# A change to a kernel

A Trainium2 kernel in raw Bass. Each change is traced through the code before it is run; then its result is given, and at the end why.

## The inputs

From the reference program:

~~~python
D_MODEL = 1024
BATCH = 1
SEQ = 256
DEPTH = 2
MIX_WIDTH = D_MODEL
HEAD_DIM = 64
DA_WIDTH = MIX_WIDTH // 2
DA_HEADS = DA_WIDTH // (2 * HEAD_DIM)
SB_WIDTH = MIX_WIDTH - DA_WIDTH
SB_HEADS = SB_WIDTH // HEAD_DIM
ROPE_DIM = HEAD_DIM // 4
ROPE_THETA = 500000.0
Q_BLOCK = 128
N_GROUPS = 4
EXPERTS_PER_GROUP = 8
N_EXPERTS = N_GROUPS * EXPERTS_PER_GROUP
TOP_K_IN_GROUP = 2
EXPERT_FF = D_MODEL // 4
RMS_EPS = 1e-6
PROJ_WIDTH = 3 * DA_WIDTH + 3 * SB_WIDTH
SPLITS = [DA_WIDTH, 2 * DA_WIDTH, 3 * DA_WIDTH, 3 * DA_WIDTH + SB_WIDTH, 3 * DA_WIDTH + 2 * SB_WIDTH]
kernel_name = 'hybrid_diffattn_stickbreak_hmoe'
_drawn_inputs = setup_inputs
def setup_inputs(seed: int = 0) -> dict:
    key = jax.random.key(seed)
    ks = jax.random.split(key, 20)
    L, D = DEPTH, D_MODEL
    f32 = jnp.float32
    def normal(k, shape, scale):
        return jax.random.normal(k, shape, f32) * scale
    def gain(k, shape):
        return 1.0 + 0.02 * jax.random.normal(k, shape, f32)
    return {
        'x': normal(ks[0], (BATCH, SEQ, D), 1.0),
        'norm1_g': gain(ks[1], (L, D)),
        'w_in': normal(ks[2], (L, D, PROJ_WIDTH), D ** -0.5),
        'q_norm_g': gain(ks[3], (L, HEAD_DIM)),
        'k_norm_g': gain(ks[4], (L, HEAD_DIM)),
        'lambda_q1': normal(ks[5], (L, HEAD_DIM), 0.1),
        'lambda_k1': normal(ks[6], (L, HEAD_DIM), 0.1),
        'lambda_q2': normal(ks[7], (L, HEAD_DIM), 0.1),
        'lambda_k2': normal(ks[8], (L, HEAD_DIM), 0.1),
        'da_out_g': gain(ks[9], (L, 2 * HEAD_DIM)),
        'sb_out_g': gain(ks[10], (L, HEAD_DIM)),
        'w_out': normal(ks[11], (L, MIX_WIDTH, D), MIX_WIDTH ** -0.5),
        'norm2_g': gain(ks[12], (L, D)),
        'w_router_group': normal(ks[13], (L, D, N_GROUPS), D ** -0.5),
        'b_router_group': normal(ks[14], (L, N_GROUPS), 0.01),
        'w_router_expert': normal(ks[15], (L, D, N_EXPERTS), D ** -0.5),
        'b_router_expert': normal(ks[16], (L, N_EXPERTS), 0.01),
        'w_gate': normal(ks[17], (L, N_EXPERTS, D, EXPERT_FF), D ** -0.5),
        'w_up': normal(ks[18], (L, N_EXPERTS, D, EXPERT_FF), D ** -0.5),
        'w_down': normal(ks[19], (L, N_EXPERTS, EXPERT_FF, D), EXPERT_FF ** -0.5),
    }
def setup_inputs(seed=0):
    import zlib
    import numpy as np
    out = dict(_drawn_inputs(seed))
    spreads = {}
    factors = {'da_out_g': 2.68,
     'b_router_group': 7.639,
     'b_router_expert': 9.212,
     'sb_out_g': 3.746,
     'norm2_g': 3.092}
    for name, (base, spread) in spreads.items():
        noise = np.random.default_rng([zlib.crc32(name.encode()), seed]).standard_normal(out[name].shape)
        drawn = base * np.exp(spread * noise) if base else spread * noise
        out[name] = jnp.asarray(drawn.astype(out[name].dtype))
    for name, factor in factors.items():
        out[name] = (out[name] * factor).astype(out[name].dtype)
    return out
~~~

## The kernel

This version passes the check below. Parts that the changes do not touch are left out, as marked.

~~~python
import math
from contextlib import ExitStack
import concourse.bass as bass
import numpy as np
from concourse import mybir
F32 = mybir.dt.float32
I32 = mybir.dt.int32
ALU = mybir.AluOpType
ACT = mybir.ActivationFunctionType
AX = mybir.AxisListType
P = 128
D = 1024
SEQ = 256
DEPTH = 2
TT = SEQ // P
KC = D // P
HD = 64
PAIRS = 4
HALF = D // 2
GROUPS, PER_GROUP, EXPERTS = 4, 8, 32
FF = D // 4
FC = FF // P
LANES = 4
SLOTS = P // LANES
ROUNDS = SEQ // SLOTS
SETS = EXPERTS // LANES
ROPE = HD // 8
# ... lines 28 to 30 left out
NEG = -1e30
# ... lines 32 to 55 stand in the diff
DAS_BANK = [(0, 1), (2, 3), (0, 1)]
# ... lines 57 to 61 left out
OP_BANK = [(2, 4), (3, 5)]
SC_BANK = [(4, 5), (6, 7)]
C_ID, C_GE, C_LT, C_ONE, C_MQ, C_MS, C_IOTA, C_REV, C_OFF, C_COS, C_SIN, C_END = np.cumsum(
# ... lines 65 to 83 left out
def decoder(nc, const, x, norm1_g, w_in, q_norm_g, k_norm_g, lambda_q1, lambda_k1, lambda_q2, lambda_k2,
            da_out_g, sb_out_g, w_out, norm2_g, w_router_group, b_router_group, w_router_expert,
            b_router_expert, w_gate, w_up, w_down, out):
    with ExitStack() as ctx:
        def sb(name, shape, dt=F32):
# ... lines 89 to 96 stand in the diff
        qkT = sb("qkT", [P, 4 * PAIRS * SEQ])
        cst = sb("cst", [P, C_END])
# ... lines 99 to 124 left out
        wgt = sb("wgt", [P, TT, EXPERTS + LANES])
        pos = sb("pos", [P, TT, EXPERTS + LANES])
        posg = sb("posg", [P, TT, LANES])
        wgg = sb("wgg", [P, TT, LANES])
        cntf = sb("cntf", [P, SETS])
        cnt = sb("cnt", [P, SETS], I32)
        ident = cst[:, C_ID:C_GE]
        tri_ge = cst[:, C_GE:C_LT]
        tri_lt = cst[:, C_LT:C_ONE]
        ones = cst[:, C_ONE:C_MQ]
# ... lines 135 to 144 stand in the diff
        sp = [xn[:, w // 2, (w % 2) * HALF:(w % 2 + 1) * HALF] for w in range(4)] + \
             [scratch[:, (12 + w) * HALF:(13 + w) * HALF] for w in range(2)]
# ... lines 147 to 150 left out
        at = [0]
# ... lines 152 to 154 left out
        hgT = take(KC * P).rearrange("p (k s) -> p k s", k=KC)
        y = take(D)
        eg, rg, tg = take(FF), take(FF), take(FF)
        act_sb = take(FF)
        actT = take(FF).rearrange("p (c s) -> p c s", c=FC)
        sel = take(TT * P).rearrange("p (t s) -> p t s", t=TT)
        selw = take(TT * P).rearrange("p (t s) -> p t s", t=TT)
        selwT2 = [take(TT * P).rearrange("p (t s) -> p t s", t=TT),
                  hTbuf[:, KC * P:KC * P + TT * P].rearrange("p (t s) -> p t s", t=TT)]
        hgT_more = hTbuf[:, 0:KC * P].rearrange("p (k s) -> p k s", k=KC)
# ... lines 165 to 185 stand in the diff
        da_ps, da_max, da_exp, da_mix = sem("da_ps"), sem("da_max"), sem("da_exp"), sem("da_mix")
        daT_ps, daT_out, o_ps = sem("daT_ps"), sem("daT_out"), sem("o_ps")
        sb_ps, sb_abs, sb_ln, sb_sp = sem("sb_ps"), sem("sb_abs"), sem("sb_ln"), sem("sb_sp")
        sb_cum, sb_arg, sb_a = sem("sb_cum"), sem("sb_arg"), sem("sb_a")
        o_sq, o_ss, o_r, o_ready = sem("o_sq"), sem("o_ss"), sem("o_r"), sem("o_ready")
        oT_ps, oT_d, oT_a = sem("oT_ps"), sem("oT_d"), sem("oT_a")
# ... lines 192 to 205 stand in the diff
            return v.unsqueeze(0).broadcast_to([P, n])
# ... lines 207 to 224 left out
        w_gate_e = w_gate.rearrange("l e (p k) f -> (l e) p (k f)", k=KC)
# ... lines 226 to 243 stand in the diff
                                eng.sem_inc(s, 1)
                with eng.Else():
# ... lines 246 to 251 stand in the diff
                    eng.sem_inc(s, MORE)
# ... lines 253 to 333 stand in the diff
        @block.gpsimd
        def _(pool):
            for l in range(1, DEPTH):
                pool.wait_ge(routed, l)
                nc.gpsimd.dma_start(g1T[:, :], gain1(l)).then_inc(g1_in[l], 16)
                for dst, src in gains(l):
                    nc.gpsimd.dma_start(dst, src).then_inc(gains_in[l], 16)
# ... lines 341 to 344 left out
        def _(act):
# ... lines 346 to 350 left out
            def norm(l, t):
# ... lines 352 to 354 left out
                act.drain().then_inc(norm_r, 1)
            def hT_half(n, t, gain):
                act.wait_ge(hT_ps, n * 2 * TT + 2 * t + 2)
                for k in range(4):
                    last = nc.scalar.activation(hT[:, 4 + k, t * P:(t + 1) * P], ps[2 * t + 1][:, k * P:(k + 1) * P],
                                                ACT.Copy, scale=gain[:, 4 + k:5 + k])
# ... lines 361 to 368 stand in the diff
                nc.scalar.activation(dst, ps[PROJ_BANK[i][t]][:, :], ACT.Copy, scale=rstd[:, t:t + 1]).then_inc(proj_out, 1)
# ... lines 370 to 401 left out
            def break_exp(l, w):
                act.wait_ge(sb_arg, l * 6 + SB_ORDER.index(w) + 1)
                nc.scalar.activation(zm[:, w, :], zm[:, w, :], ACT.Exp).then_inc(sb_a, 1)
            def oT_half(l, t):
                act.wait_ge(oT_ps, l * 4 + 2 * t + 2)
                nc.scalar.copy(hT[:, 4:8, t * P:(t + 1) * P],
                               ps[OT_BANK[t][1]][:, :].rearrange("p (k c) -> p k c", k=4)).then_inc(oT_a, 1)
# ... lines 409 to 428 stand in the diff
                    hT_half(2 * l, t, g1T)
# ... lines 430 to 482 left out
                act.wait_ge(rt_diff, 2 * l + 1)
# ... lines 484 to 498 stand in the diff
            gap = dve.drain
            def hT_half(n, t, gain):
                dve.wait_ge(hT_ps, n * 2 * TT + 2 * t + 1)
                V.tensor_tensor(hT[:, 0:4, t * P:(t + 1) * P], ps[2 * t][:, :].rearrange("p (k c) -> p k c", k=4),
                                gain[:, 0:4].unsqueeze(2).broadcast_to([P, 4, P]), ALU.mult).then_inc(hT_d, 1)
# ... lines 504 to 595 left out
            def select_slots(s, rank, sel):
# ... lines 597 to 600 left out
                gap().then_inc(s["sel_ready"], 1)
            def select_weights(s, weight, sel, selw):
                for t in range(TT):
                    V.tensor_tensor(selw[:, t, :].rearrange("p (j s) -> p j s", j=LANES),
                                    sel[:, t, :].rearrange("p (j s) -> p j s", j=LANES),
                                    weight[t].unsqueeze(2).broadcast_to(slots_shape), ALU.mult)
# ... lines 607 to 614 stand in the diff
                                    cst[:, bass.ds(r + C_OFF, 1)].unsqueeze(2).broadcast_to([P, TT, LANES]), ALU.subtract)
# ... lines 616 to 640 stand in the diff
            def into_x(s, n, done):
                for t in range(TT):
# ... lines 643 to 680 stand in the diff
            V.memset(pos[:, :, EXPERTS:], 0.0)
            V.memset(wgt[:, :, EXPERTS:], 0.0)
            for l in range(DEPTH):
# ... lines 684 to 718 left out
                for t in range(TT):
# ... lines 720 to 733 left out
                    gap().then_inc(o_ready, 1)
                    oT_half(l, t)
# ... lines 736 to 743 stand in the diff
                            hT_half(2 * l + 1, 0, g2T)
# ... lines 745 to 819 left out
                for t in range(TT):
                    V.scalar_tensor_tensor(wgt[:, t, 0:EXPERTS], oh2[:, t, :], rs[:, 6, t:t + 1], wgt[:, t, 0:EXPERTS],
# ... lines 822 to 831 stand in the diff
            MM, TR = nc.tensor.matmul, nc.tensor.transpose
            def transpose_x(t):
                for k in range(KC):
# ... lines 835 to 856 stand in the diff
                for t in range(TT):
                    proj_tile(l, i, t)
            def transpose_qk(l, i):
                if i < 2:
                    pe.wait_ge(qk_normed, l * 2 + i + 1)
                else:
                    pe.wait_ge(proj_out, l * 12 + 2 * i + 2)
# ... lines 864 to 909 left out
            def attend(l, t):
# ... lines 911 to 927 left out
                last.then_inc(o_ps, 1)
            def transpose_o(l, t):
                pe.wait_ge(o_ready, l * TT + t + 1)
# ... lines 931 to 933 left out
                        last.then_inc(oT_ps, 1)
# ... lines 935 to 945 stand in the diff
                pe.wait_ge(hT_d, (2 * l + 1) * TT + t + 1)
# ... lines 947 to 955 left out
            def ranks(l):
# ... lines 957 to 960 left out
                MM(ps[5][:, 2 * EXPERTS:3 * EXPERTS], ones, asg[:, TT, :], start=True, stop=True).then_inc(pos_ps, 1)
            def gather(s, n, sel=sel):
                pe.wait_ge(s["sel_ready"], n)
                for k in range(KC):
                    for t in range(TT):
# ... lines 966 to 995 stand in the diff
                            MM(ps[4 + h][j * SLOTS:(j + 1) * SLOTS, :], actT[:, c, j * SLOTS:(j + 1) * SLOTS],
# ... lines 997 to 1067 stand in the diff
            keep_clock(8, xn[:, 0, 0:P])
            pe.wait_ge(ident_in, 16)
            for l in range(DEPTH):
# ... lines 1071 to 1125 left out
                router(l, 1)
# ... lines 1127 to 1141 stand in the diff
def kernel(**inputs):
# ... lines 1143 to 1151 left out
~~~

## The check

Each version is built for the chip and then run in the instruction-level simulator with its race detector on. The run must end, and the outputs must be finite and agree with the reference within bounds. A version can fail by a data race, a semaphore race, a deadlock, NaN or inf, wrong values, a read of memory that it has not written, or a refusal by the build. The simulator fills memory that was never written with NaN and refuses most reads of bytes that still belong to an earlier tile. The race detector takes semaphore waits and drains, with what follows from them, as order. Queue order serves between TensorE's matmuls and transposes, except in the row-tile case below; on another engine it does not order a compute instruction's write after an earlier compute instruction's read, whatever the distance. It also counts as data races, when nothing orders them, two engines on one PSUM bank and 32-partition quadrant, reads included; two matmuls from different row tiles of one tiling mode into one bank and quadrant; and two Pool instructions in which different Q7 cores both read or both write the same 16 partitions, the cores being counted from each operand's start partition. A wait on an engine's compute instruction covers its earlier compute instructions. Most reads of SBUF or PSUM bytes last written under another tensor's name are refused, padding included.

## Change 1, to the kernel above

~~~diff
--- before.py
+++ after.py
@@ -32,24 +32,37 @@
 BIG = 64.0
 DA_Q, DA_K, DA_V, SB_Q, SB_K, SB_V = range(6)
 ORDER = [DA_Q, DA_K, SB_Q, SB_K, DA_V, SB_V]
-BLOCKS = len(ORDER) + 2
-SLOTS_W = 6
-SIDE = SLOTS_W
-SLOT = KC * HALF
-UNITS = BLOCKS + EXPERTS
-def block_slot(l, i):
-    a, b = ((0, 1), (4, 5)) if l % 2 == 0 else ((4, 5), (0, 1))
-    return (a + b + (2, 3) + a)[i]
+IN_BLOCKS = len(ORDER)
+SLOT = 2048
+PLAIN = 13
+SLOT_STAGE, SLOT_VALUES, SLOT_SCRATCH = 13, 14, 15
+SLOTS_W = 19
+PARTS = 3 * LANES
+GATE, UP, DOWN = range(3)
+GIVEN = [3, 4, 5, 6, 7, "stage", 8, 9, 10, 11, "values", "s16", "s17", "s18", "s15", 12, 13, 14, 15]
+SHARED = {"stage": SLOT_STAGE, "values": SLOT_VALUES, "s15": 15, "s16": 16, "s17": 17, "s18": 18}
+def plain(l, m):
+    return (m + 4 * l) % PLAIN
+def block_slots(l, i):
+    return [plain(l, 2 * i + half) for half in range(2)]
+def expert_slot(l, n):
+    at = GIVEN[n % SLOTS_W]
+    return SHARED[at] if isinstance(at, str) else plain(l, at)
+def part(g, kind, j):
+    return g * PARTS + kind * LANES + j
+def last_part_in(m):
+    return next(n for n in reversed(range(SETS * PARTS)) if GIVEN[n % SLOTS_W] in (m + 4, m + 4 - PLAIN))
+def arrivals():
+    count, before = [0] * SLOTS_W, {}
+    for l in range(DEPTH):
+        names = [(l, "block", i, half, block_slots(l, i)[half]) for i in range(IN_BLOCKS + 2) for half in range(2)]
+        names += [(l, "expert", n, 0, expert_slot(l, n)) for n in range(SETS * PARTS)]
+        for l_, kind, n, half, slot in names:
+            before[l_, kind, n, half] = count[slot]
+            count[slot] += 1
+    return before
 def tile_number(i, t):
     return 2 * i + t + 1 if i < 4 else 2 * 4 + 2 * t + (i - 4) + 1
-def lane_slot(l, g, j):
-    if j < 2:
-        return block_slot(l, 2 + j - 2 * (g % 2))
-    return SIDE if j == 2 and g % 2 else j
-def up_at(l, g, j):
-    return (SLOTS_W + 1) * SLOT if j == 3 and g % 2 else lane_slot(l, g, j) * SLOT + SLOT // 2
-def last_down_at(l, j):
-    return (2 if j < 2 else block_slot(l, 3)) * SLOT + (j % 2) * (SLOT // 2)
 SB_ORDER = [4, 5, 0, 1, 2, 3]
 PROJ_BANK = [(4, 5), (6, 7), (4, 5), (6, 7), (4, 5), (4, 5)]
 QKT_BANK = [(0, 1), (2, 3), (2, 3), (0, 1)]
@@ -89,8 +102,7 @@
             return ctx.enter_context(nc.sbuf_tensor(name, shape, dt))
         def sem(name):
             return ctx.enter_context(nc.semaphore(name))
-        wbuf = sb("wbuf", [P, (SLOTS_W + 1) * SLOT + SLOT // 2])
-        dnbuf = sb("dnbuf", [P, LANES, FC * D])
+        wbuf = sb("wbuf", [P, SLOTS_W * SLOT])
         x_sb = sb("x_sb", [P, TT, D])
         xn = sb("xn", [P, TT, D])
         hTbuf = sb("hTbuf", [P, KC * SEQ])
@@ -135,10 +147,11 @@
         def over(ap, n):
             return ap.unsqueeze(1).broadcast_to([P, n, ap.shape[1]])
         hT = hTbuf[:, :].rearrange("p (k t) -> p k t", k=KC)
-        stage = wbuf[:, SIDE * SLOT:SIDE * SLOT + SLOT // 2].rearrange("p (b t c) -> p b t c", b=2, t=TT)
-        v_sb = wbuf[:, SIDE * SLOT + SLOT // 2:(SIDE + 1) * SLOT]\
-            .rearrange("p (t v c) -> p t v c", t=TT, v=2)
-        scratch = dnbuf[:, :, :].rearrange("p a b -> p (a b)")
+        def slot(n):
+            return wbuf[:, n * SLOT:(n + 1) * SLOT]
+        stage = slot(SLOT_STAGE).rearrange("p (b t c) -> p b t c", b=2, t=TT)
+        v_sb = slot(SLOT_VALUES).rearrange("p (t v c) -> p t v c", t=TT, v=2)
+        scratch = wbuf[:, SLOT_SCRATCH * SLOT:]
         s_da = scratch[:, 0:6 * HALF].rearrange("p (u e c) -> p u e c", u=3, e=2)
         zm = scratch[:, 6 * HALF:12 * HALF].rearrange("p (u c) -> p u c", u=6)
         aT = [s_da[:, u, 1, :].rearrange("p (b c) -> p b c", b=4) for u in range(3)]
@@ -165,21 +178,19 @@
         selwT_more, sel_more, selw_more = [hTbuf[:, (KC + n * TT) * P:(KC + (n + 1) * TT) * P]
                                            .rearrange("p (t s) -> p t s", t=TT) for n in (1, 2, 3)]
         ps = [ctx.enter_context(nc.psum_tensor(f"bank{i}", [P, HALF], F32)) for i in range(8)]
+        first_half, more_half = slice(0, FF), slice(FF, 2 * FF)
+        GATE_BANK, UP_BANK, SELW_BANK, ACT_BANK = 2, 3, 6, 7
         zeros_ready = sem("zeros_ready")
         ident_in, const_in = sem("ident_in"), sem("const_in")
         x_in = [sem(f"x_in{t}") for t in range(TT)]
         g1_in = [sem(f"g1_in{l}") for l in range(DEPTH)]
         gains_in = [sem(f"gains_in{l}") for l in range(DEPTH)]
         par_in = [sem(f"par_in{l}") for l in range(DEPTH)]
-        block_in = [sem(f"block_in{i}") for i in range(BLOCKS)]
-        block0_rest_in = sem("block0_rest_in")
-        gu_in = [[sem(f"gu_in{p}{j}") for j in range(LANES)] for p in range(2)]
-        dn_in = [sem(f"dn_in{j}") for j in range(LANES)]
-        dn_last_in = [sem(f"dn_last_in{j}") for j in range(LANES)]
+        slot_in = [sem(f"slot_in{n}") for n in range(SLOTS_W)]
         out_done = sem("out_done")
         norm_r = sem("norm_r")
         hT_ps, hT_d, hT_a = sem("hT_ps"), sem("hT_d"), sem("hT_a")
-        proj_ps, proj_out, slot_used = sem("proj_ps"), sem("proj_out"), sem("slot_used")
+        proj_ps, proj_out, gu_used = sem("proj_ps"), sem("proj_out"), sem("gu_used")
         qk_ss, qk_r, qk_normed = sem("qk_ss"), sem("qk_r"), sem("qk_normed")
         qkT_ps, qkT_d, qkT_a = sem("qkT_ps"), sem("qkT_d"), sem("qkT_a")
         lam_dot, lam_exp = sem("lam_dot"), sem("lam_exp")
@@ -192,14 +203,13 @@
         oproj_ps, x_attn = sem("oproj_ps"), sem("x_attn")
         lg_ps, rt_diff, rt_exp, rt_asg = sem("lg_ps"), sem("rt_diff"), sem("rt_exp"), sem("rt_asg")
         pos_ps, routed = sem("pos_ps"), sem("routed")
-        STEPS = ["sel_ready", "selw_ready", "gathered", "selwT_ps", "hg_d", "hg_a", "selwT_out", "gu_ps", "gate_exp",
+        STEPS = ["sel_ready", "selw_ready", "gathered", "selwT_ps", "hg_d", "hg_a", "selwT_out", "gate_ps", "up_ps", "gate_exp",
                  "act_out", "actT_ps", "actT_out", "dn0_ps", "dn1_ps", "y_d", "y_a", "sc0_ps", "sc1_ps"]
         first = {n: sem(n) for n in STEPS}
         more = {n: sem("more_" + n) for n in STEPS}
         x_moe, x_more, x_done = sem("x_moe"), sem("x_more"), sem("x_done")
-        x_moe0 = sem("x_moe0")
         dn_used = sem("dn_used")
-        PE_MORE = [more[n] for n in ("gathered", "selwT_ps", "gu_ps", "actT_ps", "dn0_ps", "dn1_ps", "sc0_ps", "sc1_ps")]
+        PE_MORE = [more[n] for n in ("gathered", "selwT_ps", "gate_ps", "up_ps", "actT_ps", "dn0_ps", "dn1_ps", "sc0_ps", "sc1_ps")]
         ACT_MORE = [more[n] for n in ("hg_a", "gate_exp", "y_a")]
         DVE_MORE = [more[n] for n in ("sel_ready", "selw_ready", "hg_d", "selwT_out", "act_out", "actT_out", "y_d")] + [x_more]
         def bcast(v, n):
@@ -226,18 +236,16 @@
         w_up_e = w_up.rearrange("l e (p k) f -> (l e) p (k f)", k=KC)
         w_down_e = w_down.rearrange("l e (p c) d -> (l e) p (c d)", c=FC)
         MORE = ROUNDS - 1
-        GATHERS = SETS + 1
-        def second_round_early(eng, n_set, most, early):
+        arrived_before = arrivals()
+        def wait_slot(eng, l, kind, n, half, at):
+            eng.wait_ge(slot_in[at], (arrived_before[l, kind, n, half] + 1) * 16)
+        def further_rounds(eng, m, most, late, whole, owed):
             with eng.If(most > SLOTS):
-                early(eng.snap(n_set * MORE + 1))
-        def further_rounds(eng, n_set, most, late, whole, owed):
-            base = eng.snap(n_set * MORE)
-            with eng.If(most > SLOTS):
-                late(eng.snap(base + 1))
+                late(m)
                 with eng.If(most > 2 * SLOTS):
                     with eng.Fori(2, ROUNDS) as r:
                         with eng.If(most > r * SLOTS):
-                            whole(eng.snap(base + r), r)
+                            whole(eng.snap(m - 1 + r), r)
                         with eng.Else():
                             eng.drain()
                             for s in owed:
@@ -246,6 +254,7 @@
                     eng.drain()
                     for s in owed:
                         eng.sem_inc(s, MORE - 1)
+                eng.drain()
             with eng.Else():
                 eng.drain()
                 for s in owed:
@@ -253,81 +262,57 @@
         block = ctx.enter_context(nc.Block())
         @block.sync
         def _(sp_):
+            def wait_part_used(l, n):
+                used = dn_used if n % PARTS // LANES == DOWN else gu_used
+                sp_.wait_ge(used, l * SETS + n // PARTS + 1)
             def load_block(l, i):
-                free = l * UNITS + (-LANES, -LANES, 0, 0, 0, 0, 1, 2)[i]
-                if free > 0:
-                    sp_.wait_ge(slot_used, free)
-                if l > 0 and i in (1, 4):
-                    sp_.wait_ge(dn_used, l * SETS)
-                w, c = (w_in, ORDER[i] * HALF) if i < len(ORDER) else (w_out, (i - len(ORDER)) * HALF)
-                dst = wbuf[:, block_slot(l, i) * SLOT:(block_slot(l, i) + 1) * SLOT].rearrange("p (k c) -> p k c", k=KC)
-                src = w[l, :, c:c + HALF].rearrange("(p k) c -> p k c" if i < len(ORDER) else "(k p) c -> p k c", p=P)
-                if i == 0:
-                    sp_.dma_start(dst[:, 0:KC // 2, :], src[:, 0:KC // 2, :]).then_inc(block_in[0], 16)
-                    sp_.dma_start(dst[:, KC // 2:, :], src[:, KC // 2:, :]).then_inc(block0_rest_in, 16)
+                w, c = (w_in, ORDER[i] * HALF) if i < IN_BLOCKS else (w_out, (i - IN_BLOCKS) * HALF)
+                src = w[l, :, c:c + HALF].rearrange("(p k) c -> p k c" if i < IN_BLOCKS else "(k p) c -> p k c", p=P)
+                for half in range(2):
+                    m = 2 * i + half
+                    if m >= PLAIN:
+                        sp_.wait_ge(proj_ps, l * 12 + tile_number((m - PLAIN) // 2, TT - 1))
+                    elif l > 0:
+                        wait_part_used(l - 1, last_part_in(m))
+                    at = block_slots(l, i)[half]
+                    sp_.dma_start(slot(at).rearrange("p (k c) -> p k c", c=HALF),
+                                  src[:, half * KC // 2:(half + 1) * KC // 2, :]).then_inc(slot_in[at], 16)
+            def wait_given(l, n):
+                at = GIVEN[n]
+                if at == "stage":
+                    sp_.wait_ge(qkT_ps, l * 8 + 8)
+                elif at == "s15":
+                    sp_.wait_ge(o_ss, (l + 1) * TT)
+                elif isinstance(at, str):
+                    sp_.wait_ge(o_ps, (l + 1) * TT)
+                elif at < 2 * IN_BLOCKS:
+                    sp_.wait_ge(proj_ps, l * 12 + tile_number(at // 2, TT - 1))
                 else:
-                    sp_.dma_start(dst, src).then_inc(block_in[i], 16)
-            def load_gate(l, g, parity, j):
-                at = lane_slot(l, parity, j) * SLOT
-                sp_.dma_start(wbuf[:, at:at + SLOT // 2], w_gate_e[g * LANES + (l * EXPERTS + j)]).then_inc(gu_in[parity][j], 16)
-            def load_up(l, g, parity, j):
-                at = up_at(l, parity, j)
-                sp_.dma_start(wbuf[:, at:at + SLOT // 2], w_up_e[g * LANES + (l * EXPERTS + j)]).then_inc(gu_in[parity][j], 16)
-            def load_gu(l, g, parity, j):
-                load_gate(l, g, parity, j)
-                load_up(l, g, parity, j)
-            LAST = SETS - 1
-            def load_rest(l, g, parity):
-                sp_.wait_ge(slot_used, g * LANES + (l * UNITS + BLOCKS))
-                load_gate(l, g, parity, 3)
-                if g is LAST:
-                    if l + 1 < DEPTH:
-                        load_block(l + 1, 0)
+                    sp_.wait_ge(oproj_ps, l * 4 + 3 + (at - 2 * IN_BLOCKS) // 2)
+            def load_part(l, n):
+                g, kind, j = n // PARTS, n % PARTS // LANES, n % LANES
+                if n < SLOTS_W:
+                    wait_given(l, n)
                 else:
-                    load_gu(l, g + 1, 1 - parity, 0)
-                if g is LAST:
-                    for j in range(LANES):
-                        at = last_down_at(l, j)
-                        sp_.dma_start(wbuf[:, at:at + SLOT // 2], w_down_e[LAST * LANES + l * EXPERTS + j])\
-                           .then_inc(dn_last_in[j], 16)
-                else:
-                    sp_.wait_ge(dn_used, g + l * SETS)
-                    for j in range(LANES):
-                        load_dn(l, g, j)
-                    load_gu(l, g + 1, 1 - parity, 1)
-                    load_gu(l, g + 1, 1 - parity, 2)
-                    load_up(l, g + 1, 1 - parity, 3)
-            def load_dn(l, g, j):
-                sp_.dma_start(dnbuf[:, j, :], w_down_e[g * LANES + (l * EXPERTS + j)]).then_inc(dn_in[j], 16)
+                    wait_part_used(l, n - SLOTS_W)
+                at = expert_slot(l, n)
+                sp_.dma_start(slot(at), (w_gate_e, w_up_e, w_down_e)[kind][l * EXPERTS + g * LANES + j])\
+                   .then_inc(slot_in[at], 16)
             sp_.dma_start(x_sb[:, 0, :], x[0, 0:P, :]).then_inc(x_in[0], 16)
             sp_.dma_start(ident, const[:, C_ID:C_GE]).then_inc(ident_in, 16)
             sp_.dma_start(g1T[:, :], gain1(0)).then_inc(g1_in[0], 16)
             sp_.dma_start(x_sb[:, 1, :], x[0, P:2 * P, :]).then_inc(x_in[1], 16)
             for l in range(DEPTH):
-                for i in range(BLOCKS):
-                    if l == 0 or i > 0:
-                        load_block(l, i)
+                for i in range(IN_BLOCKS + 2):
+                    load_block(l, i)
                     if l == 0 and i == 1:
                         sp_.dma_start(cst[:, C_GE:], const[:, C_GE:]).then_inc(const_in, 16)
                         for dst, src in gains(0):
                             sp_.dma_start(dst, src).then_inc(gains_in[0], 16)
                         for dst, src in params(0):
                             sp_.dma_start(dst, src).then_inc(par_in[0], 16)
-                for j in range(LANES):
-                    sp_.wait_ge(slot_used, l * UNITS + 3 + j)
-                    load_gu(l, 0, 0, j)
-                sp_.wait_ge(o_ready, (l + 1) * TT)
-                for j in range(LANES):
-                    load_dn(l, 0, j)
-                load_gu(l, 1, 1, 2)
-                load_up(l, 1, 1, 3)
-                for j in range(2):
-                    sp_.wait_ge(slot_used, l * UNITS + BLOCKS - 1 + j)
-                    load_gu(l, 1, 1, j)
-                with sp_.Fori(0, SETS // 2 - 1) as h:
-                    load_rest(l, sp_.snap(h * 2 + 1), 1)
-                    load_rest(l, sp_.snap(h * 2 + 2), 0)
-                load_rest(l, LAST, 1)
+                for n in range(SETS * PARTS):
+                    load_part(l, n)
             sp_.wait_ge(x_done, DEPTH)
             sp_.dma_start(out[0].rearrange("(t p) d -> p t d", p=P), x_sb[:, :, :]).then_inc(out_done, 16)
             sp_.wait_ge(out_done, 16)
@@ -361,8 +346,6 @@
                 last.then_inc(hT_a, 1)
             def proj_tile(l, i, t):
                 act.wait_ge(proj_ps, l * 12 + tile_number(i, t))
-                if t == TT - 1:
-                    act.sem_inc(slot_used, 1)
                 if i in (2, 3):
                     act.wait_ge(qkT_ps, l * 8 + 2 * (i - 2) + 2)
                 dst = stage[:, i % 2, t, :] if i < 4 else v_sb[:, t, i - 4, :]
@@ -409,20 +392,29 @@
             def gather_copy(s, n, dst):
                 act.wait_ge(s["gathered"], n)
                 nc.scalar.copy(dst[:, 4:8, :], ps[1][:, :].rearrange("p (k s) -> p k s", k=4)).then_inc(s["hg_a"], 1)
-            def gate(s, n):
-                act.wait_ge(s["gu_ps"], n)
-                nc.scalar.activation(eg, ps[2][:, 0:FF], ACT.Exp, scale=-1.0).then_inc(s["gate_exp"], 1)
+            def gate(s, n, half):
+                act.wait_ge(s["gate_ps"], n)
+                nc.scalar.activation(eg, ps[GATE_BANK][:, half], ACT.Exp, scale=-1.0).then_inc(s["gate_exp"], 1)
             def y_copy(s, n):
                 act.wait_ge(s["dn1_ps"], n)
                 nc.scalar.copy(y[:, HALF:], ps[5][:, :]).then_inc(s["y_a"], 1)
-            def early(n):
-                gather_copy(more, n, hgT_more)
-                gate(more, n)
-            def late(n):
-                y_copy(more, n)
-            def whole(n, r):
-                early(n)
-                late(n)
+            def whole(m, r):
+                gather_copy(more, m, hgT_more)
+                gate(more, m, more_half)
+                y_copy(more, m)
+            def expert_set(l, g, most):
+                n = l * SETS + g + 1
+                m = (n - 1) * MORE + 1
+                with act.If(most > SLOTS):
+                    gather_copy(more, m, hgT_more)
+                gate(first, n, first_half)
+                with act.If(most > SLOTS):
+                    act.wait_ge(first["act_out"], n)
+                    gate(more, m, more_half)
+                if g + 1 < SETS:
+                    gather_copy(first, n + 1, hgT)
+                y_copy(first, n)
+                further_rounds(act, m, most, lambda m: y_copy(more, m), whole, ACT_MORE)
             for l in range(DEPTH):
                 act.wait_ge(g1_in[l], 16)
                 for t in range(TT):
@@ -484,15 +476,10 @@
                 nc.scalar.activation(r4[:, 1], r4[:, 0], ACT.Exp).then_inc(rt_exp, 1)
                 act.wait_ge(rt_diff, 2 * l + 2)
                 nc.scalar.activation(rs[:, 5, :], rs[:, 4, :], ACT.Exp).then_inc(rt_exp, 1)
-                gather_copy(first, l * GATHERS + 1, hgT)
+                gather_copy(first, l * SETS + 1, hgT)
                 act.wait_ge(routed, l + 1)
-                with act.Fori(0, SETS) as g:
-                    most = act.value_load(cnt[0:1, bass.ds(g, 1)], min_val=0, max_val=SEQ)
-                    gate(first, act.snap(g + l * SETS + 1))
-                    gather_copy(first, act.snap(g + l * GATHERS + 2), hgT)
-                    second_round_early(act, g + l * SETS, most, early)
-                    y_copy(first, act.snap(g + l * SETS + 1))
-                    further_rounds(act, g + l * SETS, most, late, whole, ACT_MORE)
+                for g in range(SETS):
+                    expert_set(l, g, act.value_load(cnt[0:1, g:g + 1], min_val=0, max_val=SEQ))
         @block.vector
         def _(dve):
             V = nc.vector
@@ -607,8 +594,8 @@
                 gap().then_inc(s["selw_ready"], 1)
             def select(s, g, r, sel, selw):
                 for t in range(TT):
-                    V.tensor_copy(posg[:, t, :], pos[:, t, bass.ds(g * LANES, LANES)])
-                    V.tensor_copy(wgg[:, t, :], wgt[:, t, bass.ds(g * LANES, LANES)])
+                    V.tensor_copy(posg[:, t, :], pos[:, t, g * LANES:(g + 1) * LANES])
+                    V.tensor_copy(wgg[:, t, :], wgt[:, t, g * LANES:(g + 1) * LANES])
                 gap()
                 if r is not None:
                     V.tensor_tensor(posg[:, :, :], posg[:, :, :],
@@ -616,25 +603,26 @@
                     gap()
                 select_slots(s, [posg[:, t, :] for t in range(TT)], sel)
                 select_weights(s, [wgg[:, t, :] for t in range(TT)], sel, selw)
-            def gather_copy(s, n, dst, dst_w, bank):
+            def gather_copy(s, n, dst, dst_w, half):
                 dve.wait_ge(s["gathered"], n)
                 V.tensor_copy(dst[:, 0:4, :], ps[0][:, :].rearrange("p (k s) -> p k s", k=4)).then_inc(s["hg_d"], 1)
                 dve.wait_ge(s["selwT_ps"], n)
-                V.tensor_copy(dst_w.rearrange("p t s -> p (t s)"), ps[bank][:, 0:TT * P]).then_inc(s["selwT_out"], 1)
-            def activate(s, n):
+                V.tensor_copy(dst_w.rearrange("p t s -> p (t s)"), ps[SELW_BANK][:, half]).then_inc(s["selwT_out"], 1)
+            def activate(s, n, half):
                 dve.wait_ge(s["gate_exp"], n)
                 V.tensor_scalar(rg, eg, 1.0, None, ALU.add)
                 gap()
                 V.reciprocal(rg, rg)
                 gap()
-                V.tensor_tensor(tg, ps[2][:, 0:FF], rg, ALU.mult)
-                gap()
+                V.tensor_tensor(tg, ps[GATE_BANK][:, half], rg, ALU.mult)
+                gap()
+                dve.wait_ge(s["up_ps"], n)
                 V.tensor_tensor(act_sb.rearrange("p (c f) -> p f c", c=FC),
-                                ps[2][:, FF:2 * FF].rearrange("p (f c) -> p f c", c=FC),
+                                ps[UP_BANK][:, half].rearrange("p (f c) -> p f c", c=FC),
                                 tg.rearrange("p (f c) -> p f c", c=FC), ALU.mult).then_inc(s["act_out"], 1)
-            def act_copy(s, n):
+            def act_copy(s, n, half):
                 dve.wait_ge(s["actT_ps"], n)
-                V.tensor_copy(actT.rearrange("p c s -> p (c s)"), ps[3][:, 0:FF]).then_inc(s["actT_out"], 1)
+                V.tensor_copy(actT.rearrange("p c s -> p (c s)"), ps[ACT_BANK][:, half]).then_inc(s["actT_out"], 1)
             def y_copy(s, n):
                 dve.wait_ge(s["dn0_ps"], n)
                 V.tensor_copy(y[:, 0:HALF], ps[4][:, :]).then_inc(s["y_d"], 1)
@@ -643,38 +631,35 @@
                     dve.wait_ge(s[f"sc{t}_ps"], n)
                     for h in range(2):
                         c = slice(h * HALF, (h + 1) * HALF)
-                        last = V.tensor_tensor(x_sb[:, t, c], x_sb[:, t, c], ps[SC_BANK[t][h]][:, :], ALU.add)
-                    if t == 0 and s is first:
-                        last.then_inc(x_moe0, 1)
+                        V.tensor_tensor(x_sb[:, t, c], x_sb[:, t, c], ps[SC_BANK[t][h]][:, :], ALU.add)
                 gap().then_inc(done, 1)
-            def expert_set(l, g, parity):
-                most = dve.value_load(cnt[0:1, bass.ds(g, 1)], min_val=0, max_val=SEQ)
-                dve.wait_ge(first["selwT_ps"], g + (l * GATHERS + 1))
-                select(first, g + 1, None, sel, selw)
-                with dve.If(most > SLOTS):
-                    select(more, g, 1, sel_more, selw_more)
-                n = dve.snap(g + l * SETS + 1)
-                activate(first, n)
-                act_copy(first, n)
-                gather_copy(first, dve.snap(g + l * GATHERS + 2), hgT, selwT2[1 - parity], 6)
-                def early(m):
-                    gather_copy(more, m, hgT_more, selwT_more, 7)
-                    activate(more, m)
+            def expert_set(l, g, most):
+                n = l * SETS + g + 1
+                m = (n - 1) * MORE + 1
                 def late(m):
+                    act_copy(more, m, more_half)
                     y_copy(more, m)
                     into_x(more, m, x_more)
                 def whole(m, r):
                     select(more, g, r, sel_more, selw_more)
-                    early(m)
-                    act_copy(more, m)
+                    gather_copy(more, m, hgT_more, selwT_more, more_half)
+                    activate(more, m, more_half)
                     late(m)
-                second_round_early(dve, g + l * SETS, most, early)
+                with dve.If(most > SLOTS):
+                    select(more, g, 1, sel_more, selw_more)
+                    gather_copy(more, m, hgT_more, selwT_more, more_half)
+                if g + 1 < SETS:
+                    dve.wait_ge(first["selwT_ps"], n)
+                    select(first, g + 1, None, sel, selw)
+                activate(first, n, first_half)
+                if g + 1 < SETS:
+                    gather_copy(first, n + 1, hgT, selwT2[(g + 1) % 2], first_half)
+                act_copy(first, n, first_half)
+                with dve.If(most > SLOTS):
+                    activate(more, m, more_half)
                 y_copy(first, n)
-                with dve.If(most > SLOTS):
-                    dve.wait_ge(first["dn1_ps"], n)
-                    act_copy(more, dve.snap(g * MORE + (l * SETS * MORE + 1)))
                 into_x(first, n, x_moe)
-                further_rounds(dve, g + l * SETS, most, late, whole, DVE_MORE)
+                further_rounds(dve, m, most, late, whole, DVE_MORE)
             dve.sem_inc(x_moe, 1)
             dve.sem_inc(x_more, 1)
             V.memset(xn[:, 0, 0:P], 0.0).then_inc(zeros_ready, 1)
@@ -736,8 +721,6 @@
                 for t in range(TT):
                     for h in range(2):
                         dve.wait_ge(oproj_ps, l * 4 + 2 * t + h + 1)
-                        if t == TT - 1:
-                            dve.sem_inc(slot_used, 1)
                         c = slice(h * HALF, (h + 1) * HALF)
                         V.tensor_tensor(x_sb[:, t, c], x_sb[:, t, c], ps[OP_BANK[t][h]][:, :], ALU.add).then_inc(x_attn, 1)
                         if t == 1 and h == 0:
@@ -822,10 +805,9 @@
                                            ALU.mult, ALU.add)
                 gap().then_inc(routed, 1)
                 select_weights(first, [wgt[:, t, 0:LANES] for t in range(TT)], sel, selw)
-                gather_copy(first, l * GATHERS + 1, hgT, selwT2[0], 6)
-                with dve.Fori(0, SETS // 2) as pair:
-                    for parity in range(2):
-                        expert_set(l, dve.snap(pair * 2 + parity), parity)
+                gather_copy(first, l * SETS + 1, hgT, selwT2[0], first_half)
+                for g in range(SETS):
+                    expert_set(l, g, dve.value_load(cnt[0:1, g:g + 1], min_val=0, max_val=SEQ))
                 gap().then_inc(x_done, 1)
         @block.tensor
         def _(pe):
@@ -835,22 +817,21 @@
                     last = TR(ps[2 * t + k // 4][:, (k % 4) * P:(k % 4 + 1) * P], x_chunked[:, t, k, :], ident)
                     if k % 4 == 3:
                         last.then_inc(hT_ps, 1)
-            def block_of(l, i):
-                return wbuf[:, block_slot(l, i) * SLOT:(block_slot(l, i) + 1) * SLOT].rearrange("p (k c) -> p k c", k=KC)
+            def block_rows(l, i, k):
+                at = block_slots(l, i)[k // (KC // 2)]
+                return slot(at).rearrange("p (k c) -> p k c", c=HALF)[:, k % (KC // 2), :]
             def proj_tile(l, i, t):
-                if t == 0:
-                    pe.wait_ge(block_in[i], (l + 1) * 16)
                 if i == 0:
                     pe.wait_ge(hT_d, 2 * l * TT + t + 1)
                     pe.wait_ge(hT_a, 2 * l * TT + t + 1)
                 if i >= 2:
                     before = i - 1 if i == 5 else i - 2
                     pe.wait_ge(proj_out, l * 12 + tile_number(before, t))
-                w = block_of(l, i)
                 for k in range(KC):
-                    if i == 0 and k == KC // 2:
-                        pe.wait_ge(block0_rest_in, (l + 1) * 16)
-                    last = MM(ps[PROJ_BANK[i][t]][:, :], hT[:, k, t * P:(t + 1) * P], w[:, k, :],
+                    if t == 0 and k % (KC // 2) == 0:
+                        half = k // (KC // 2)
+                        wait_slot(pe, l, "block", i, half, block_slots(l, i)[half])
+                    last = MM(ps[PROJ_BANK[i][t]][:, :], hT[:, k, t * P:(t + 1) * P], block_rows(l, i, k),
                               start=(k == 0), stop=(k == KC - 1))
                 last.then_inc(proj_ps, 1)
             def proj(l, i):
@@ -935,11 +916,11 @@
             def out_proj(l, t, h):
                 pe.wait_ge(oT_d, l * TT + t + 1)
                 pe.wait_ge(oT_a, l * TT + t + 1)
-                i = len(ORDER) + h
-                pe.wait_ge(block_in[i], (l + 1) * 16)
-                w = block_of(l, i)
+                i = IN_BLOCKS + h
+                for half in range(2):
+                    wait_slot(pe, l, "block", i, half, block_slots(l, i)[half])
                 for k in range(KC):
-                    last = MM(ps[OP_BANK[t][h]][:, :], hT[:, k, t * P:(t + 1) * P], w[:, k, :],
+                    last = MM(ps[OP_BANK[t][h]][:, :], hT[:, k, t * P:(t + 1) * P], block_rows(l, i, k),
                               start=(k == 0), stop=(k == KC - 1))
                 last.then_inc(oproj_ps, 1)
             def router(l, t):
@@ -966,30 +947,40 @@
                         last = MM(ps[k // 4][:, (k % 4) * P:(k % 4 + 1) * P], xn[:, t, k * P:(k + 1) * P], sel[:, t, :],
                                   start=(t == 0), stop=(t == TT - 1))
                 last.then_inc(s["gathered"], 1)
-            def transpose_weights(s, n, bank, selw=selw):
+            def transpose_weights(s, n, half, selw=selw):
                 pe.wait_ge(s["selw_ready"], n)
                 for t in range(TT):
-                    last = TR(ps[bank][:, t * P:(t + 1) * P], selw[:, t, :], ident)
+                    last = TR(ps[SELW_BANK][:, half.start + t * P:half.start + (t + 1) * P], selw[:, t, :], ident)
                 last.then_inc(s["selwT_ps"], 1)
-            halves = wbuf[:, :].rearrange("p (n k f) -> p n k f", k=KC, f=FF)
-            def gate_up(s, n, src, l, parity):
+            def expert_pass(bank, half, src, l, g, kind):
+                for k in range(KC):
+                    for j in range(LANES):
+                        w = slot(expert_slot(l, part(g, kind, j))).rearrange("p (k f) -> p k f", k=KC)
+                        last = MM(ps[bank][j * SLOTS:(j + 1) * SLOTS, half], src[:, k, j * SLOTS:(j + 1) * SLOTS],
+                                  w[:, k, :], start=(k == 0), stop=(k == KC - 1))
+                return last
+            def wait_parts(l, g, kind):
+                for j in range(LANES):
+                    n = part(g, kind, j)
+                    wait_slot(pe, l, "expert", n, 0, expert_slot(l, n))
+            def gate_up(s, n, half, src, l, g):
                 pe.wait_ge(s["hg_d"], n)
                 pe.wait_ge(s["hg_a"], n)
-                for k in range(KC):
-                    for j in range(LANES):
-                        gate, up = 2 * lane_slot(l, parity, j), up_at(l, parity, j) * 2 // SLOT
-                        MM(ps[2][j * SLOTS:(j + 1) * SLOTS, :].rearrange("p (a f) -> p a f", a=2),
-                           src[:, k, j * SLOTS:(j + 1) * SLOTS], halves[:, gate:up + 1:up - gate, k, :],
-                           start=(k == 0), stop=(k == KC - 1))
-                pe.drain().then_inc(s["gu_ps"], 1)
-            def transpose_act(s, n):
+                wait_parts(l, g, GATE)
+                expert_pass(GATE_BANK, half, src, l, g, GATE)
+                pe.drain().then_inc(s["gate_ps"], 1)
+                wait_parts(l, g, UP)
+                expert_pass(UP_BANK, half, src, l, g, UP)
+                pe.drain().then_inc(s["up_ps"], 1)
+            def transpose_act(s, n, half):
                 pe.wait_ge(s["act_out"], n)
                 for c in range(FC):
-                    last = TR(ps[3][:, c * P:(c + 1) * P], act_sb[:, c * P:(c + 1) * P], ident)
+                    last = TR(ps[ACT_BANK][:, half.start + c * P:half.start + (c + 1) * P], act_sb[:, c * P:(c + 1) * P], ident)
                 last.then_inc(s["actT_ps"], 1)
-            def down(s, l, last):
-                at = [wbuf[:, last_down_at(l, j):last_down_at(l, j) + SLOT // 2] if last else dnbuf[:, j, :]
-                      for j in range(LANES)]
+            def down(s, n, l, g):
+                pe.wait_ge(s["actT_out"], n)
+                wait_parts(l, g, DOWN)
+                at = [slot(expert_slot(l, part(g, DOWN, j))) for j in range(LANES)]
                 for h in range(2):
                     for c in range(FC):
                         for j in range(LANES):
@@ -997,71 +988,65 @@
                                at[j][:, c * D + h * HALF:c * D + (h + 1) * HALF], start=(c == 0), stop=(c == FC - 1))
                     pe.drain().then_inc(s[f"dn{h}_ps"], 1)
             def scatter(s, n, weights):
+                pe.wait_ge(s["selwT_out"], n)
                 pe.wait_ge(s["y_d"], n)
                 pe.wait_ge(s["y_a"], n)
                 for t in range(TT):
                     for h in range(2):
                         last = MM(ps[SC_BANK[t][h]][:, :], weights[:, t, :], y[:, h * HALF:(h + 1) * HALF], start=True, stop=True)
                     last.then_inc(s[f"sc{t}_ps"], 1)
-            def expert_set(l, g, parity, last):
-                for j in range(LANES):
-                    pe.wait_ge(gu_in[parity][j], g * 16 + (l * SETS + 2 - parity) * 16)
-                gate_up(first, g + (l * GATHERS + 1), hgT, l, parity)
-                most = pe.value_load(cnt[0:1, bass.ds(g, 1)], min_val=0, max_val=SEQ)
-                n = pe.snap(g + l * SETS + 1)
-                with pe.If(most <= SLOTS):
-                    pe.sem_inc(slot_used, LANES)
-                following = pe.snap(g + l * GATHERS + 2)
-                gather(first, following)
-                pe.wait_ge(x_moe, g + (l * SETS + 1))
-                pe.wait_ge(x_more, g * MORE + (l * SETS * MORE + 1))
-                pe.wait_ge(first["selwT_out"], g + (l * GATHERS + 1))
-                transpose_weights(first, following, 6)
-                transpose_act(first, n)
-                def early(m):
-                    pe.wait_ge(first["hg_d"], g + (l * GATHERS + 2))
-                    pe.wait_ge(first["hg_a"], g + (l * GATHERS + 2))
-                    gather(more, m, sel_more)
-                    transpose_weights(more, m, 7, selw_more)
-                    gate_up(more, m, hgT_more, l, parity)
-                    pe.wait_ge(more["selwT_out"], m)
-                    with pe.If(most <= 2 * SLOTS):
-                        pe.sem_inc(slot_used, LANES)
+            def expert_set(l, g, most):
+                n = l * SETS + g + 1
+                m = (n - 1) * MORE + 1
                 def late(m):
-                    pe.wait_ge(more["actT_out"], m)
-                    pe.wait_ge(x_moe0, n)
-                    down(more, l, last)
-                    with pe.If(most <= 2 * SLOTS):
-                        pe.sem_inc(dn_used, 1)
-                    pe.wait_ge(x_moe, g + (l * SETS + 2))
+                    pe.wait_ge(x_moe, n + 1)
+                    transpose_act(more, m, more_half)
+                    down(more, m, l, g)
                     scatter(more, m, selwT_more)
                 def whole(m, r):
                     pe.wait_ge(x_more, m)
+                    if g + 1 < SETS:
+                        pe.wait_ge(first["hg_d"], n + 1)
+                        pe.wait_ge(first["hg_a"], n + 1)
                     gather(more, m, sel_more)
-                    transpose_weights(more, m, 7, selw_more)
-                    gate_up(more, m, hgT_more, l, parity)
-                    transpose_act(more, m)
-                    pe.wait_ge(more["actT_out"], m)
-                    down(more, l, last)
+                    transpose_weights(more, m, more_half, selw_more)
+                    gate_up(more, m, more_half, hgT_more, l, g)
+                    transpose_act(more, m, more_half)
+                    down(more, m, l, g)
+                    scatter(more, m, selwT_more)
+                with pe.If(most > SLOTS):
+                    pe.wait_ge(first["hg_d"], n)
+                    pe.wait_ge(first["hg_a"], n)
+                    pe.wait_ge(x_moe, n)
+                    pe.wait_ge(x_more, m)
+                    gather(more, m, sel_more)
+                    transpose_weights(more, m, more_half, selw_more)
+                gate_up(first, n, first_half, hgT, l, g)
+                with pe.If(most > SLOTS):
+                    gate_up(more, m, more_half, hgT_more, l, g)
                     pe.wait_ge(more["selwT_out"], m)
-                    scatter(more, m, selwT_more)
-                second_round_early(pe, g + l * SETS, most, early)
-                for j in range(LANES):
-                    if last:
-                        pe.wait_ge(dn_last_in[j], (l + 1) * 16)
-                    else:
-                        pe.wait_ge(dn_in[j], g * 16 + (l * (SETS - 1) + 1) * 16)
-                pe.wait_ge(first["actT_out"], n)
-                down(first, l, last)
+                with pe.If(most <= 2 * SLOTS):
+                    pe.sem_inc(gu_used, 1)
+                if g + 1 < SETS:
+                    gather(first, n + 1)
+                    pe.wait_ge(x_moe, n)
+                    pe.wait_ge(x_more, m)
+                    pe.wait_ge(first["selwT_out"], n)
+                    transpose_weights(first, n + 1, first_half)
+                else:
+                    pe.wait_ge(x_moe, n)
+                    pe.wait_ge(x_more, m)
+                transpose_act(first, n, first_half)
+                down(first, n, l, g)
                 with pe.If(most <= SLOTS):
                     pe.sem_inc(dn_used, 1)
+                if g + 1 < SETS:
+                    pe.wait_ge(first["selwT_out"], n + 1)
+                scatter(first, n, selwT2[g % 2])
+                further_rounds(pe, m, most, late, whole, PE_MORE)
                 with pe.If(most > SLOTS):
-                    transpose_act(more, pe.snap(g * MORE + (l * SETS * MORE + 1)))
-                pe.wait_ge(first["selwT_out"], g + (l * GATHERS + 2))
-                scatter(first, n, selwT2[parity])
-                further_rounds(pe, g + l * SETS, most, late, whole, PE_MORE)
-                with pe.If(most > 2 * SLOTS):
-                    pe.sem_inc(slot_used, LANES)
+                    with pe.If(most > 2 * SLOTS):
+                        pe.sem_inc(gu_used, 1)
                     pe.sem_inc(dn_used, 1)
             x_chunked = x_sb[:, :, :].rearrange("p t (c k) -> p t k c", k=KC)
             pe.wait_ge(zeros_ready, 1)
@@ -1127,15 +1112,11 @@
                 keep_clock(12)
                 ranks(l)
                 keep_clock(4)
-                gather(first, l * GATHERS + 1)
-                transpose_weights(first, l * GATHERS + 1, 6)
+                gather(first, l * SETS + 1)
+                transpose_weights(first, l * SETS + 1, first_half)
                 pe.wait_ge(routed, l + 1)
-                with pe.Fori(0, SETS // 2 - 1) as pair:
-                    expert_set(l, pe.snap(pair * 2), 0, False)
-                    expert_set(l, pe.snap(pair * 2 + 1), 1, False)
-                with pe.Fori(SETS // 2 - 1, SETS // 2) as pair:
-                    expert_set(l, pe.snap(pair * 2), 0, False)
-                    expert_set(l, pe.snap(pair * 2 + 1), 1, True)
+                for g in range(SETS):
+                    expert_set(l, g, pe.value_load(cnt[0:1, g:g + 1], min_val=0, max_val=SEQ))
 NAMES = ["x", "norm1_g", "w_in", "q_norm_g", "k_norm_g", "lambda_q1", "lambda_k1", "lambda_q2", "lambda_k2",
          "da_out_g", "sb_out_g", "w_out", "norm2_g", "w_router_group", "b_router_group", "w_router_expert",
          "b_router_expert", "w_gate", "w_up", "w_down"]
~~~

### Trace

1. Hunks in order.
- Constants: `SLOT` 2048, 19 slots, one expert part per slot through `GIVEN`; `arrivals()` counts loads per slot.
- `dnbuf` removed; `stage` is slot 13, `v_sb` slot 14, `scratch` slots 15 to 18 of `wbuf`.
- Banks: gate 2, up 3, selw 6, act 7, each split into `first_half` and `more_half`.
- Semaphores: `slot_in[n]`, `gu_used`, `gate_ps`, `up_ps` added; `slot_used`, `x_moe0` removed.
- `further_rounds` takes `m` and gains a drain.
- SP loader rewritten and unrolled.
- ACT, DVE and PE `expert_set` reordered and unrolled over `g`.
- `proj_tile` and `out_proj` use `wait_slot`.

2. Space. `wbuf` was 7×4096+2048 = 30720 floats plus `dnbuf` 8192, 38912 in all. Now 19×2048 = 38912. Equal. `scratch` stays 8192 floats.

3. Block loads, l=0. Halves m=0..12 go to slots 0..12. m=13, 14, 15 reuse slots 0, 1, 2 and wait for `proj_ps` at tile_number(0,1)=2, 2 and tile_number(1,1)=4, the last tiles that read them. For l=1, m=0 is slot 4, given as `GIVEN` value 4; m=9 is slot 0, value 13, but m+4=13 or 0 matches 13; m=12 is slot 3, m+4−13=3. The wait is on the last part there. That closes.

4. Expert slots. `GIVEN` covers plain 3..12, 13..15 (slots 0..2 at l=0) and six shared slots: 19 distinct. Part n waits for the use of part n−19. Can that deadlock? n=19 (g=1, up) waits `gu_used`≥1, from set 0. n=27 (g=2) waits on part 8, `dn_used`≥1. The awaited part is always in an earlier set. With most>64, `gu_used` comes after `further_rounds`, which needs only the parts of set g. No cycle. Each branch combination increments `gu_used` and `dn_used` once per set.

5. Shared slots, first load. "stage" waits `qkT_ps`≥8, the transposes that read it; DVE's normalising writes precede them through `qk_normed`. "values", s16 to s18 wait `o_ps`≥2; s15 waits `o_ss`≥2. The old code waited `o_ready` for all of `dnbuf`. Whether DVE or ACT still touch slots 16 to 18 after `o_ps` is decided in omitted lines. The MoE temporaries from `take` also come from omitted lines.

6. Bank 2, round one. PE writes `ps[2][:, 0:256]` in `gate_up(first)` and signals `gate_ps`. ACT reads it in `gate(first)`, DVE in `activate(first)` after `gate_exp`. With most≤32 the next write is set g+1, after `transpose_act` waited on `act_out`. Ordered.

7. Bank 2 with most>32. PE runs:
`gate_up(first, n, first_half, ...)` then `gate_up(more, m, more_half, hgT_more, l, g)`.
The second call waits `more["hg_d"]`, `more["hg_a"]` and the part loads, then writes `ps[2][:, 256:512]` on all four quadrants. On ACT, `gather_copy(more)` comes before `gate(first)`, so `hg_a` says nothing about ACT's read of `ps[2][:, 0:256]`. On DVE, `gather_copy(more)` comes before `activate(first)`, so `hg_d` says nothing about the reads of `ps[2]` and `ps[3]` first halves. PE never waits `first["gate_exp"]` or `first["act_out"]` before these matmuls. The Trainium skill, "PSUM — Partial Sum Buffer", states that a TensorE write and a reader collide on one bank and quadrant even at disjoint columns, and the check counts it. The old `early` came after `transpose_act(first, n)`, which waited on `act_out`; that wait is gone from this path. The line `act.wait_ge(first["act_out"], n)` orders only ACT against DVE.

8. Is that branch taken? `most` appears to be the largest token count among the four experts of a set; the lines that form `cnt` are left out. 256 tokens with top-2 give 512 assignments over 32 experts, mean 16. `norm2_g` is scaled by 3 and the biases by 8 to 9 (std about 0.08 to 0.09 against logits of std about 3), so skew from bias is small. Skew from a shared component in the residual stream is likely, above all in layer 1 after scaled attention output. A count over 32 among 64 expert-layer pairs is plausible but not certain; the tuning of the second round suggests it occurs.

9. Branch-free paths. Bank 6: `transpose_weights(first, n+1)` follows `x_moe`≥n and `selwT_out`≥n; `scatter` writes banks 6, 7 after `selwT_out`≥n+1 and `actT_out`. Bank 7: `transpose_act` follows `x_moe`≥n. For the last set, `scatter` waits `selwT_out`≥n. Banks 0, 1: `gather(first, n+1)` follows `hg_d`, `hg_a`≥n; in the more branch `gate_up(more)` waited on more copies. `hgT` rewrite follows `gathered`, which covers earlier matmuls. `sel` rewrite waits `selwT_ps`≥n. Banks 4, 5 in `down` follow `x_moe`≥n. `y` rewrite follows `dn` signals later than the previous scatter. `act_sb` rewrite for set g+1 follows `up_ps`, after the earlier transpose. `eg` rewrite follows `gate_ps` n+1, after `act_out` n. These close.

10. More branch, other places. Bank 6: `transpose_weights(more)` at the top does not wait `first["selwT_out"]`≥n; for g=0 DVE's `select(more)` follows the first copy and a drain, and `selw_ready` carries it. DVE's `activate(more)` writes `act_sb` after `act_copy(first)`, which waited `actT_ps`. In `late`, `transpose_act(more)` follows `x_moe`≥n+1. Closed.

11. Registers. Sixteen unrolled `value_load` calls per engine plus snaps and `Fori` loops could exhaust registers at build; the Trainium skill does not say how many exist. This stays an open possibility, not a finding. `pe.value_load` now runs before `gate_up`, after `routed`. The slices `g*LANES` no longer reach the padding.

12. Semaphore increments by `pe.sem_inc(gu_used, 1)` follow a drain in `gate_up`; `dn_used` follows the drain in `down`, or the new drain in `further_rounds`. Each `slot_in` has one DMA in flight, since the next load waits for use of the previous.

13. Weighing. The printed lines show an unordered TensorE write against ACT and DVE reads on banks 2 and 3 whenever an expert of a set exceeds 32 tokens; the loosened waits of step 5 add a possible SBUF race. A build refusal over registers would come first but nothing printed establishes it. The forecast is a data race, a PSUM bank conflict at `gate_up(more, ...)`.

Verdict before the run: it fails with a data race (chance of passing: 17 in 100).

### Result

The version failed with a data race.

~~~text
PsumBankConflict: PSUM bank conflict (core 0): PE WRITE(bank2) and the earlier DVE READ(bank2) both use PSUM bank 2, partitions 0-31, and nothing orders them: the earlier instruction is DVE instruction #308 and engine PE is only synchronized with DVE instructions through #296.
Prior Instruction I-3497 : DVE TensorTensor out=[dt.float32@qkT_set+2560:[[4096, 128], [1, 256]]] in=[dt.float32@bank2_set:[[512, 128], [1, 256]], dt.float32@qkT_set+2304:[[4096, 128], [1, 256]]] op=AluOpType.mult 
Current Instruction I-9054 :  PE Matmult wait:S[slot_in2]>=96 out=[dt.float32@bank2_set+256:[[512, 32], [1, 256]]] in=[dt.float32@wbuf_set+24576:[[38912, 128], [1, 256]], dt.float32@hTbuf_set:[[2048, 128], [1, 32]]] start_tensor_calc=True stop_tensor_calc=False tile_size=(128, 32) tile_position=(0, 0) 
~~~

## Trying a fix

Step 7 found this: PE I-9054 is the `gate_up(more, ...)` matmul into `bank2_set+256`, DVE I-3497 (#308) the `tg` multiply of `activate(first, ...)`, beyond #296. PE needs `first["act_out"]` at n, which covers banks 2 and 3 and, through `gate_exp`, ACT's read.

~~~diff
--- before.py
+++ after.py
@@ -1024,4 +1024,5 @@
                 gate_up(first, n, first_half, hgT, l, g)
                 with pe.If(most > SLOTS):
+                    pe.wait_ge(first["act_out"], n)
                     gate_up(more, m, more_half, hgT_more, l, g)
                     pe.wait_ge(more["selwT_out"], m)
~~~

`act_out` at n follows ACT's read of bank 2 and DVE's reads of banks 2 and 3. It cannot deadlock: DVE reaches `activate(first, ...)` after copies whose PE signals come earlier, and PE has already signalled `gate_ps` and `up_ps`. No count or space changes. The remaining risk is a fault the stop hid, above all in layer 1 or in the loosened waits for the shared slots, whose last users partly stand in left-out lines. Chance of passing: 82 in 100.

The patched version passed the check.

The pass confirms that the added wait closes the reported conflict, that the branch does not deadlock and that nothing behind it fails the check; the patched version was not run on a chip. The patch cures the fault. It gives up the overlap of the second round's gate matmuls with `activate(first, ...)`. A separate signal after the `tg` multiply could release bank 2 earlier, with `act_out` kept for bank 3.

## Why change 1 failed

The deciding rule is in the message and on the Trainium skill page "PSUM — Partial Sum Buffer": two engines on one bank and quadrant collide even at disjoint columns. Before the change both rounds also used bank 2, but `early` ran after `transpose_act(first, n)`, which waits for `act_out`. By that page a chip would raise `PSUM_COLLISION`, and readers could get wrong data, if the accesses overlap (not run).

The trace in hindsight. Step 7 decided it. The result settles step 8: the branch was taken already in layer 0 (set 6, counted from 0). It does not show which layer has the more uneven counts; on that, step 8 was a guess on left-out lines. Step 11's register doubt is settled: the kernel built. Step 5 rested on left-out lines; its possible SBUF race on slots 16 to 18 was not reported, and the patched version keeps those waits and passes. Step 10 closed bank 6 only for g=0; for later sets PE had already waited, before the previous set's `scatter`, for `first["selwT_out"]` to reach this set's n.

To carry over. When two rounds are given halves of one PSUM bank, or a round's matmuls are moved earlier, check that TensorE's writes are ordered, directly or through other waits, after the other round's last ScalarE and VectorE accesses to the same bank and quadrant. Disjoint columns give no protection, and branches that depend on data need the same trace.
